# A change to a kernel

A Trainium2 kernel in raw Bass. Each change is traced through the code before it is run; then its result is given, and at the end why.

## The inputs

From the reference program:

~~~python
D_MODEL = 1024
BATCH = 1
SEQ = 512
DEPTH = 2
DEC_BATCH = 8
DEC_SEQ = 1
PAST_LEN = 2048
PAGE_SIZE = 128
N_EVEN = (DEPTH + 1) // 2
N_ODD = DEPTH // 2
D_FF = ((8 * D_MODEL // 3 + 127) // 128) * 128
RMS_EPS = 1e-6
ROPE_THETA = 10000.0
CHUNK = 128
Q_BLOCK = 128
RET_HEADS = 4
RET_DK = D_MODEL // 8
RET_DV = D_MODEL // 4
SSM_HEADS = 16
SSM_HEAD_DIM = 64
SSM_D_INNER = SSM_HEADS * SSM_HEAD_DIM
SSM_STATE = 64
SSM_GROUPS = 2
CONV_W = 4
CONV_DIM = SSM_D_INNER + 2 * SSM_GROUPS * SSM_STATE
HYB_IN = 2 * RET_HEADS * RET_DK + 2 * RET_HEADS * RET_DV + SSM_D_INNER + CONV_DIM + SSM_HEADS
HYB_MIX = RET_HEADS * RET_DV + SSM_D_INNER
MLA_HEADS = 16
Q_LORA = 512
KV_LORA = 256
QK_NOPE = 64
QK_ROPE = 32
V_DIM = 64
MLA_IN = Q_LORA + KV_LORA + QK_ROPE
MLA_SCALE = (QK_NOPE + QK_ROPE) ** -0.5
kernel_name = 'hybrid_retention_ssd_mla_macaron_step'
~~~

The reference program's inputs, by name, type and shape:

~~~text
x_prompt: float32 [1, 512, 1024]
x_sample: float32 [8, 1, 1024]
state_ret: float32 [1, 8, 4, 128, 256]
state_ssm: float32 [1, 8, 16, 64, 64]
state_conv: float32 [1, 8, 3, 1280]
cache_ckv: float32 [1, 160, 128, 256]
cache_krope: float32 [1, 160, 128, 32]
page_table: int32 [8, 16]
norm_ffn1: float32 [2, 1024]
ffn1_w_in: float32 [2, 1024, 5632]
ffn1_w_out: float32 [2, 2816, 1024]
norm_mix: float32 [2, 1024]
norm_ffn2: float32 [2, 1024]
ffn2_w_in: float32 [2, 1024, 5632]
ffn2_w_out: float32 [2, 2816, 1024]
hyb_w_in: float32 [1, 1024, 5392]
hyb_w_out: float32 [1, 2048, 1024]
hyb_conv_w: float32 [1, 4, 1280]
hyb_conv_b: float32 [1, 1280]
hyb_dt_bias: float32 [1, 16]
hyb_a_log: float32 [1, 16]
hyb_d_skip: float32 [1, 16]
hyb_norm_w: float32 [1, 1024]
mla_w_in: float32 [1, 1024, 800]
mla_q_norm_w: float32 [1, 512]
mla_kv_norm_w: float32 [1, 256]
mla_w_uq: float32 [1, 512, 1536]
mla_w_uk: float32 [1, 256, 16, 64]
mla_w_uv: float32 [1, 256, 16, 64]
mla_w_o: float32 [1, 1024, 1024]
final_norm_w: float32 [1024]
~~~

## The kernel

This version passes the check below. Parts that the changes do not touch are left out, as marked.

~~~python
import numpy as np
import concourse.bass as bass
from concourse import mybir
from contextlib import ExitStack
F32 = mybir.dt.float32
F32R = mybir.dt.float32r
I32 = mybir.dt.int32
ALU = mybir.AluOpType
ACT = mybir.ActivationFunctionType
AX = mybir.AxisListType
P = 128
D = 1024
KD = D // P
NP_ = 512
NS = 8
T = NP_ + NS
TH = T // 2
TQ = T // 4
NTT = NP_ // P
FF = 2816
KF = FF // P
# ... lines 22 to 25 left out
RH, RDK, RDV = 4, 128, 256
SH, SHD = 16, 64
CONV_W = 4
XBC = 10
MH, NOPE, ROPE, VD = 16, 64, 32, 64
QL, KVL = 512, 256
MLA_SCALE = (NOPE + ROPE) ** -0.5
NEG = -1e30
R = 4
CW = 4 * P
# ... lines 36 to 41 stand in the diff
V_COLS = 180
NORM_COL = [V_FFN1[0], V_MIX[0], V_FFN2[0], V_FFN1[1], V_MIX[1], V_FFN2[1], V_FINAL]
class Shared:
    pass
class Plan:
    def __init__(self):
        self.n, self.turns = 0, [0, 0]
        self.set_of, self.turn_of = {}, {}
        self.first, self.count = {}, {}
        self.chunks = []
        self.order = []
    def step(self, name, chunks=0, unused=0):
        s = self.n % 2
        self.set_of[name], self.turn_of[name] = s, self.turns[s]
        self.turns[s] += 1
        self.n += 1
        self.first[name], self.count[name] = len(self.chunks), chunks + unused
        for c in range(chunks):
            self.chunks.append((name, c == chunks - 1, True))
        for c in range(unused):
            self.chunks.append((name, False, False))
        self.order.append(name)
# ... lines 64 to 73 stand in the diff
        if ph in FFNS:
            ffn_steps(plan, ph)
        elif ph == "hyb":
            hyb_steps(plan)
        else:
            mla_steps(plan)
    plan.step("final stats")
    while len(plan.chunks) % R:
        plan.chunks.append(("pad", False, False))
    for _ in range(R):
        plan.chunks.append(("pad", False, False))
    return plan
STORES = {"hyb": 4, "mla": 2}
FFNS = ("a0", "b0", "a1", "b1")
PHASES = ("a0", "hyb", "b0", "a1", "mla", "b1")
# ... lines 89 to 96 left out
    for g, after in enumerate(("ssm xT0", "ssm xT1", "ssm prep")):
# ... lines 98 to 165 left out
def program(nc, io, phases=PHASES):
    plan = make_plan(phases)
    NCH = len(plan.chunks)
    BASE = SCRATCH + 128
    cursor = [BASE]
    def at(name, shape, offset, dtype=F32):
        return nc.alloc_sbuf_tensor_at(name, shape, dtype, offset=offset)
    def sb(name, shape, dtype=F32):
# ... lines 174 to 176 left out
    XT, _ = sb("residual", [P, KD, T])
    XHR, XH_OFF = sb("x_high", [P, KD, ROW], F32R)
    XLR, XL_OFF = sb("x_low", [P, KD, ROW], F32R)
    XH, XL = XHR[:, :, 0:T], XLR[:, :, 0:T]
    WRAW, _ = sb("w_raw", [P, R, CW])
    WH, WH_OFF = sb("w_high", [P, R, CW], F32R)
    WL, _ = sb("w_low", [P, R, CW], F32R)
    RSTD, RSTD_OFF = sb("rstd", [P, T])
    SQS, SQS_OFF = sb("square_sums", [P, T])
    cursor[0] += 4 * T
    SQT, SQT_OFF = sb("squares", [P, 2, T])
    VT, VT_OFF = sb("variance", [P, 4, TQ])
    GU, GU_OFF = sb("gate_up", [P, 2, 2, T])
    SGT, SG_OFF = sb("silu_gate", [P, 2, T])
    HT, HT_OFF = sb("hidden", [P, 2, T])
    PV, _ = sb("vectors", [P, V_COLS])
    CON, _ = sb("constants", [P, 5, P])
    REGION = cursor[0]
# ... lines 195 to 202 stand in the diff
    sem = lambda name: stack.enter_context(nc.semaphore(name))
    w_loaded = [sem(f"w_loaded{i}") for i in range(R)]
    w_high = sem("w_high_done")
    w_split = sem("w_split_done")
    w_used = sem("w_used")
    acc_full = [sem(f"acc_full{i}") for i in range(2)]
    acc_free = [sem(f"acc_free{i}") for i in range(2)]
# ... lines 210 to 214 left out
    xh_done, xl_done = sem("x_high_done"), sem("x_low_done")
    stats_full, spread_full = sem("norm_sums_full"), sem("rstd_spread")
    rcp_done, root_done, rstd_done = sem("rcp_done"), sem("root_done"), sem("rstd_done")
    silu_done, hid_done = sem("silu_done"), sem("hidden_done")
    hh_done, hl_done = sem("hidden_high_done"), sem("hidden_low_done")
    dve_seq, act_seq, pool_seq = sem("dve_seq"), sem("act_seq"), sem("pool_seq")
# ... lines 221 to 226 stand in the diff
        return PS[:, bank0(step):bank0(step) + banks, 0:TH]
    def halves(ap):
        return ap.rearrange("p (b t) -> p b t", b=2)
    def wait_full(eng, step, i=None):
        n = plan.turn_of[step] + 1
        eng.wait_ge(acc_full[plan.set_of[step]], n if i is None else n + i)
    def wait_free(eng, step, i=None):
        n = plan.turn_of[step] + 1
        eng.wait_ge(acc_free[plan.set_of[step]], n if i is None else n + i)
    def acquire(pe, step, i=None):
        n = plan.turn_of[step]
        if n:
            pe.wait_ge(acc_free[plan.set_of[step]], n if i is None else n + i)
    nn_of = {}
    for n, ph in enumerate(phases):
        nn_of[ph] = n
    NN = len(phases)
    norm_col = [NORM_COL[PHASES.index(ph)] for ph in phases] + [V_FINAL]
    ffn_index = {f: n for n, f in enumerate(ph for ph in phases if ph in FFNS)}
    def wait_stored(eng, f):
        n = nn_of[f]
        if n and phases[n - 1] in STORES:
            eng.wait_ge(out_stored, 16 * sum(STORES[ph] for ph in phases[:n] if ph in STORES))
    def slot_free(eng, n, i=None, used=0, split=0):
        if n < R:
            return
        step, last, real = plan.chunks[n - R]
        if not real:
            eng.wait_ge(w_split, n - R + 1 if i is None else split * i + (n - R + 1))
        elif last:
            wait_full(eng, step, i)
        else:
            k = plan.used_through(n - R)
            eng.wait_ge(w_used, k if i is None else used * i + k)
    def split_high(act, n, i=None, used=0, split=0, per_slot=0):
        slot = n % R
        k = 16 * (n // R + 1)
        act.wait_ge(w_loaded[slot], k if i is None else 16 * per_slot * i + k)
        slot_free(act, n, i, used, split)
        nc.scalar.activation(WH[:, slot, :], WRAW[:, slot, :], ACT.Copy).then_inc(w_high, 1)
    def split_low(dve, n, i=None, per=0):
        slot = n % R
        dve.wait_ge(w_high, n + 1 if i is None else per * i + (n + 1))
        nc.vector.tensor_tensor(WL[:, slot, :], WRAW[:, slot, :], WH[:, slot, :].bitcast(F32),
                                ALU.subtract).then_inc(w_split, 1)
    def gemm(pe, step, mtiles, ktiles, rhs, i=None, split=0, before_k=None, cols=TH):
        acquire(pe, step, i)
        first, b0 = plan.first[step], bank0(step)
        blocks = [(k, m) for k in range(ktiles) for m in range(mtiles)]
        for c in range((len(blocks) + 3) // 4):
            n = first + c
            slot = n % R
            for j, (k, m) in enumerate(blocks[4 * c:4 * c + 4]):
                if before_k and m == 0:
                    before_k(k)
                if j == 0:
                    pe.wait_ge(w_split, n + 1 if i is None else split * i + (n + 1))
                wh, wl = (w[:, slot, j * P:(j + 1) * P] for w in (WH, WL))
                xh, xl = rhs(k)
                for w, x, start, stop in ((wh, xh, k == 0, False), (wh, xl, False, False),
                                          (wl, xh, False, k == ktiles - 1)):
                    for half in range(2):
                        mm = nc.tensor.matmul(PS[:, b0 + 2 * m + half, 0:cols], w,
                                              x[:, half * cols:(half + 1) * cols], start=start, stop=stop)
            if 4 * c + 4 >= len(blocks):
# ... lines 292 to 297 stand in the diff
        terms = [SQS[:]]
        if nn == 0:
            terms = [SQ0[:, t, :] for t in range(KD)]
            pe.wait_ge(c_loaded, 16)
        if nn == NN:
            terms += [SQT[:, 0, :], SQT[:, 1, :]]
        b0 = bank0(step)
        for n, term in enumerate(terms):
            if nn == 0:
                pe.wait_ge(squares_done, n // 2 + 1)
            elif n:
# ... lines 309 to 311 left out
            for q in range(4):
                mm = nc.tensor.matmul(PS[32 * q:32 * q + 32, b0, TH:TH + TQ], ONES[:, 0:32], term[:, q * TQ:(q + 1) * TQ],
                                      start=n == 0, stop=n == len(terms) - 1)
        mm.then_inc(stats_full, 1)
    def pe_spread(pe, step, nn):
        pe.wait_ge(root_done, nn + 1)
        b0 = bank0(step)
# ... lines 319 to 324 left out
    def first_wait(pe, nn):
        return lambda k: pe.wait_ge(xl_done, KD * nn + k + 1)
    e = Shared()
    e.AFTER, e.GU, e.GU_OFF, e.IDENT, e.NEGM, e.ONES = AFTER, GU, GU_OFF, IDENT, NEGM, ONES
    e.PS, e.PV, e.REGION, e.RSTD, e.SQS_OFF, e.RSTD_OFF = PS, PV, REGION, RSTD, SQS_OFF, RSTD_OFF
    e.SQT_OFF, e.UPTO, e.VT_OFF, e.WH, e.WH_OFF, e.WL = SQT_OFF, UPTO, VT_OFF, WH, WH_OFF, WL
    e.XH, e.XH_OFF, e.XL, e.acc, e.acc_free = XH, XH_OFF, XL, acc, acc_free
    e.acc_full, e.acquire, e.at, e.bank0, e.first_wait = acc_full, acquire, at, bank0, first_wait
    e.gemm, e.halves, e.io, e.nc, e.nn_of = gemm, halves, io, nc, nn_of
    e.out_stored, e.pe_stats, e.phases, e.plan, e.sem = out_stored, pe_stats, phases, plan, sem
    e.w_split, e.w_used, e.wait_free, e.wait_full, e.x_rhs = w_split, w_used, wait_free, wait_full, x_rhs
# ... lines 336 to 338 left out
    block = stack.enter_context(nc.Block())
    @block.sync
    def _(sp):
        def chunk(n):
            if n >= R:
                sp.wait_ge(w_split, n + 1 - R)
            sp.dma_start(WRAW[:, n % R, :], io["weights"][n]).then_inc(w_loaded[n % R], 16)
        def weight_chunks(n0, n1):
            n0, n1 = max(n0, R), NCH if n1 is None else n1
# ... lines 348 to 350 left out
            if n1 // R - n0 // R > 1:
                with sp.Fori(n0 // R, n1 // R) as i:
                    for s in range(R):
                        sp.wait_ge(w_split, R * i + (s + 1 - R))
                        sp.dma_start(WRAW[:, s, :], io["weights"][bass.ds(R * i + s, 1)]
                                     .rearrange("a p n -> (a p) n")).then_inc(w_loaded[s], 16)
                n0 = n1 // R * R
            for n in range(n0, n1):
                chunk(n)
        sp.dma_start(XT[:, 0, :], io["x"][:, 0, :]).then_inc(x_first, 16)
        chunk(0)
        sp.dma_start(XT[:, 1, :], io["x"][:, 1, :]).then_inc(x_loaded[0], 16)
        for pair in range(1, 4):
            tiles = slice(2 * pair, 2 * pair + 2)
            sp.dma_start(XT[:, tiles, :], io["x"][:, tiles, :]).then_inc(x_loaded[pair], 16)
# ... lines 366 to 370 left out
        for t in range(KD):
            sp.wait_ge(y_done, t + 1)
            sp.dma_start(io["y"][:, t, :], XT[:, t, :]).then_inc(y_stored, 16)
        for s in range(R):
            sp.wait_ge(w_loaded[s], 16 * (NCH // R))
        sp.wait_ge(y_stored, 16 * KD)
    @block.tensor
    def _(pe):
        def ffn(f):
            nn = nn_of[f]
# ... lines 381 to 396 stand in the diff
            nc.tensor.matmul(PS[:, b, 0:256], WARM[:, 0:P], WARM[:], start=True, stop=True)
        for ph in phases:
            if ph in FFNS:
                ffn(ph)
            elif ph == "hyb":
                hy.pe(pe)
            else:
                ml.pe(pe)
        acquire(pe, "final stats")
        pe_stats(pe, "final stats", NN)
        pe_spread(pe, "final stats", NN)
    @block.scalar
    def _(act):
        ahead = [0]
        def splits(k):
            for _ in range(k):
                split_high(act, ahead[0])
                ahead[0] += 1
        def squares(nn, pair):
# ... lines 416 to 424 left out
            if nn == NN and pair == 3:
                for m in range(2):
                    act.wait_ge(last_done, m + 1)
                    nc.scalar.activation(SQT[:, m, :], XT[:, 6 + m, :], ACT.Square).then_inc(squares_done, 1)
            else:
                nc.scalar.activation(SQT[:], XT[:, 2 * pair:2 * pair + 2, :], ACT.Square).then_inc(squares_done, 1)
        def highs(nn, pair, tiles=range(2)):
            for m in tiles:
                t = 2 * pair + m
                nc.scalar.activation(XH[:, t, :], XT[:, t, :], ACT.Copy,
                                     scale=PV[:, norm_col[nn] + t:norm_col[nn] + t + 1]).then_inc(xh_done, 1)
# ... lines 436 to 493 stand in the diff
        act.wait_ge(v_loaded, 16)
        act.wait_ge(x_first, 16)
        highs(0, 0, range(1))
        splits(1)
        act.wait_ge(x_loaded[0], 16)
        highs(0, 0, range(1, 2))
# ... lines 500 to 506 left out
        env.splits, env.squares, env.highs, env.stats = splits, squares, highs, stats
# ... lines 508 to 516 left out
    def _(dve):
        ahead = [0]
        seq = [0]
        def splits(k):
            for _ in range(k):
                split_low(dve, ahead[0])
                ahead[0] += 1
# ... lines 524 to 527 left out
        def lows(nn, pair, tiles=range(2)):
            for m in tiles:
                t = 2 * pair + m
                dve.wait_ge(xh_done, KD * nn + t + 1)
                nc.vector.scalar_tensor_tensor(XL[:, t, :], XT[:, t, :],
                                               PV[:, norm_col[nn] + t:norm_col[nn] + t + 1],
                                               XH[:, t, :].bitcast(F32), ALU.mult,
                                               ALU.subtract).then_inc(xl_done, 1)
        def stats(step, nn):
            dve.wait_ge(stats_full, nn + 1)
            link(nc.vector.tensor_scalar(VT[:, 0, :], PS[:, bank0(step), TH:TH + TQ], 1.0 / D, EPS, ALU.mult, ALU.add))
            nc.vector.reciprocal(VT[:, 1, :], VT[:, 0, :]).then_inc(rcp_done, 1)
            if nn == NN:
                dve.wait_ge(spread_full, nn + 1)
            else:
# ... lines 543 to 570 stand in the diff
                for m in range(2):
                    x = halves(XT[:, 2 * pair + m, :])
                    ins = nc.vector.scalar_tensor_tensor(x, acc(step)[:, 2 * m:2 * m + 2, :], scale, x, ALU.mult, ALU.add)
                    ins.then_inc(acc_free[plan.set_of[step]] if m else last_done, 1)
                wait_free(dve, step)
                dve.sem_inc(last_done, 1)
                return
            x = XT[:, 2 * pair:2 * pair + 2, :].rearrange("p m (b t) -> p (m b) t", b=2)
            nc.vector.scalar_tensor_tensor(x, acc(step), scale, x, ALU.mult,
# ... lines 580 to 615 stand in the diff
        nc.vector.memset(WARM[:], 0.0).then_inc(table_set, 1)
        dve.wait_ge(v_loaded, 16)
        dve.wait_ge(x_first, 16)
        lows(0, 0, range(1))
        splits(1)
        dve.wait_ge(x_loaded[0], 16)
# ... lines 622 to 627 left out
        env.splits, env.lows, env.stats, env.residual, env.link, env.seq = splits, lows, stats, residual, link, seq
# ... lines 629 to 642 left out
    def _(pool):
        pool.dma_start(CON[:], io["constants"]).then_inc(c_loaded, 16)
        halves_added = [0]
        def norm_sums(nn):
            for pair in range(4):
# ... lines 648 to 651 left out
                if pair == 0:
                    nc.gpsimd.tensor_tensor(SQS[:], SQT[:, 0, :], SQT[:, 1, :], ALU.add).then_inc(squares_added, 1)
                else:
                    pool.wait_ge(squares_added, q - 4)
                    nc.gpsimd.tensor_tensor(SQS[:], SQS[:], SQT[:, 0, :], ALU.add).then_inc(sum_half, 1)
                    halves_added[0] += 1
                    pool.wait_ge(sum_half, halves_added[0])
                    nc.gpsimd.tensor_tensor(SQS[:], SQS[:], SQT[:, 1, :], ALU.add).then_inc(squares_added, 1)
# ... lines 660 to 662 left out
        for ph in phases:
            if ph in FFNS:
                norm_sums(nn_of[ph] + 1)
            elif ph == "hyb":
                hy.pool(pool, env)
            else:
# ... lines 669 to 678 stand in the diff
def single(w):
    k = w.shape[0]
    return w.reshape(k // 512, 4, P, P).transpose(0, 2, 1, 3).reshape(-1, P, CW)
def columns(v):
    return v.reshape(-1, P).T
def lay_out(q, phases=PHASES):
# ... lines 685 to 687 left out
    for ph in phases:
# ... lines 689 to 691 left out
        elif ph == "hyb":
            wi = a["hyb_w_in"][0]
            groups = pairs(wi[:, :5376]).reshape(21, 4, P, CW)
            groups = list(groups) + [single(np.concatenate([wi[:, 5376:], np.zeros((D, P - SH), f)], 1))]
# ... lines 696 to 735 left out
def hyb_parts(e):
    nc, io, plan, at, sem, PS = e.nc, e.io, e.plan, e.at, e.sem, e.PS
    REGION, ZONE = e.REGION, e.RSTD_OFF
    IDENT, ONES, UPTO, AFTER, NEGM, PV, RSTD = e.IDENT, e.ONES, e.UPTO, e.AFTER, e.NEGM, e.PV, e.RSTD
    acc, bank0, halves = e.acc, e.bank0, e.halves
    wait_full, wait_free, acquire = e.wait_full, e.wait_free, e.acquire
    full = lambda step: e.acc_full[plan.set_of[step]]
    free = lambda step: e.acc_free[plan.set_of[step]]
    nn = e.nn_of["hyb"]
    before = e.phases[nn - 1] if nn else None
    XH, XL = e.XH, e.XL
# ... lines 747 to 757 left out
    RAW = at("qk_unrotated", [P, 2, 2, T], REGION + 41600)
# ... lines 759 to 844 left out
    def pe(pe):
        def transposes(step, items, waits=()):
# ... lines 847 to 931 left out
            def out(h):
                t = h // 2
                return PS[64 * (h % 2):64 * (h % 2) + 64, b + h // 8, (t % 4) * P:(t % 4 + 1) * P]
# ... lines 935 to 983 left out
        def ret_values(h):
            step = ("ret O", h)
            acquire(pe, step)
            wait_free(pe, ("ret S", h))
# ... lines 988 to 1027 left out
        hin(16, before_k=e.first_wait(pe, nn))
        e.pe_stats(pe, ("hin", 16), nn)
        hin(21, before_k=e.spread_at(pe, 6, ("hin", 16), nn))
# ... lines 1031 to 1040 left out
        hin(18, before_k=dt_turns)
        hin(19, before_k=lambda k: pe.wait_ge(dtt_read, 1) if k == 0 else None)
# ... lines 1043 to 1045 left out
        hin(1, before_k=cumulative_logs)
# ... lines 1047 to 1120 left out
        def ret_sample_norm(k):
            if k != 6:
                return
            wait_free(pe, "ssm spread")
# ... lines 1125 to 1141 left out
        hin(11, before_k=ret_sample_norm)
# ... lines 1143 to 1155 left out
    def act(act, a):
        def conv_group(g, last=False):
# ... lines 1158 to 1161 left out
            for m in range(2):
# ... lines 1163 to 1165 left out
                nc.scalar.activation(CACC[:, m, 0:NP_], CR[:, 2 * (g % 2) + m, 0:NP_], ACT.Identity, bias=bias,
                                     scale=w0).then_inc(tap_done, 1)
# ... lines 1168 to 1186 left out
        def choices():
            eye = lambda r0, r1, c0, n, w: IDENT[r0:r1, c0:c0 + n].unsqueeze(2).broadcast_to([r1 - r0, n, w])
            for r0, r1, c0 in ((0, 96, 64), (96, P, 96)):
                nc.scalar.activation(CUR[r0:r1, :].rearrange("p (h i) -> p h i", h=SH), eye(r0, r1, c0, SH, P), ACT.Copy,
                                     scale=-1.0)
# ... lines 1192 to 1217 left out
        nc.scalar.activation(DE[:], DE[:], ACT.Exp, scale=-1.0).then_inc(dt_exp, 1)
# ... lines 1219 to 1235 left out
        step = "ssm prep"
# ... lines 1237 to 1268 left out
        step = "ret sT"
# ... lines 1270 to 1281 left out
        def y_squares(i):
# ... lines 1283 to 1285 left out
            if i == 2:
                wait_free(act, ("ret S", 3))
# ... lines 1288 to 1300 left out
        for h in range(RH):
# ... lines 1302 to 1314 left out
            if h == RH - 1:
                wait_free(act, ("ret O", 3))
# ... lines 1317 to 1332 left out
        for t in range(8):
# ... lines 1334 to 1336 left out
            nc.scalar.activation(YH[:, t, :], XS[:, t, :], ACT.Copy,
                                 scale=PV[:, V_HNORM + t:V_HNORM + t + 1]).then_inc(yh_done, 1)
# ... lines 1339 to 1343 left out
        for t in range(6):
# ... lines 1345 to 1347 left out
            nc.scalar.activation(XH[:, t, 0:NP_], OB[:, t, 0:NP_], ACT.Copy).then_inc(mh_done, 1)
# ... lines 1349 to 1351 left out
        nc.scalar.activation(XH[:, :, NP_:T], OB[:, :, NP_:T], ACT.Copy).then_inc(osh_done, 1)
        for t in range(6, 8):
            act.wait_ge(og_done, 2)
            nc.scalar.activation(XH[:, t, 0:NP_], OB[:, t, 0:NP_], ACT.Copy).then_inc(mh_done, 1)
        a.splits(1)
        for g in range(4):
            a.splits((2, 6, 6, 4)[g])
            if g == 3:
                for p in range(3):
                    act.wait_ge(e.w_used, plan.used_through(plan.first[("hout", 3)] + 4 + p))
# ... lines 1362 to 1367 left out
    def dve(dve, a):
# ... lines 1369 to 1395 left out
        def conv_samples():
# ... lines 1397 to 1402 left out
            nc.vector.tensor_tensor(SCV[:], SCV[:], TAP0[:], ALU.add).then_inc(scv_done, 1)
        def rotate(g, tiles=range(2)):
            wait_free(dve, ("hin", g))
            for m in tiles:
                t = 2 * g + m
                dst = (QT if t < 4 else KT)[:, t % 4, :]
                scale = 1.0 if t < 4 else RDK ** -0.5
                src = RAW[:, g % 2, m, :]
# ... lines 1411 to 1416 left out
                nc.vector.tensor_tensor(dst, dst, ROT[:, m, :], ALU.add).then_inc(rot_done, 1)
# ... lines 1418 to 1436 left out
        step = ("hin", 21)
# ... lines 1438 to 1452 left out
        nc.vector.tensor_tensor(DX[0:NS, NTT, :], PS[0:NS, b, 64:80], bias[0:NS], ALU.add).then_inc(dtt_read, 1)
# ... lines 1454 to 1501 left out
        step = "ssm prep"
# ... lines 1503 to 1669 left out
        step = "ret norm"
# ... lines 1671 to 1680 left out
        step = "ssm norm"
# ... lines 1682 to 1686 left out
        step = "ret spread"
# ... lines 1688 to 1699 left out
        step = "ssm spread"
# ... lines 1701 to 1863 left out
def mla_parts(e):
    nc, io, plan, at, sem, PS = e.nc, e.io, e.plan, e.at, e.sem, e.PS
    REGION, GU_OFF, ZONE = e.REGION, e.GU_OFF, e.RSTD_OFF
    IDENT, NEGM, ONES, PV, RSTD = e.IDENT, e.NEGM, e.ONES, e.PV, e.RSTD
    acc, bank0, halves = e.acc, e.bank0, e.halves
    wait_full, wait_free, acquire = e.wait_full, e.wait_free, e.acquire
    full = lambda step: e.acc_full[plan.set_of[step]]
    free = lambda step: e.acc_free[plan.set_of[step]]
    nn = e.nn_of["mla"]
    before = e.phases[nn - 1] if nn else None
    XH, XL = e.XH, e.XL
# ... lines 1875 to 1943 left out
    OT_TILES = [(0, 4), (4, 7), (7, 8)]
# ... lines 1945 to 1948 left out
    SA, SB = PS[:, bank0(("att S", 1)) + 3, :], PS[:, bank0(("att TO", 0)) + 3, :]
    rl_done, scaled = sem("row_rcp_done"), sem("probs_scaled")
# ... lines 1951 to 1959 left out
    def pe(pe):
        def transposes(step, items, waits=()):
# ... lines 1962 to 1973 left out
        step = "mla cnorm"
# ... lines 1975 to 1993 left out
        for g in range(8):
            e.gemm(pe, ("uq", g), 2, 4, lambda k: (XQH[:, k, :], XQL[:, k, :]),
                   before_k=latent_spread if g == 0 else None)
        step = "smp qlat"
# ... lines 1998 to 2066 left out
        for g in range(4):
            e.gemm(pe, ("uk", g), 2, 2, lambda k: (CKH[:, k, :], CKL[:, k, :]), cols=NP_ // 2,
                   before_k=(lambda k: pe.wait_ge(ck_done, k + 1)) if g == 0 else None)
        for g in range(2):
# ... lines 2071 to 2073 left out
            for ct in range(2):
                n = plan.first[step] + ct
                pe.wait_ge(e.w_split, n + 1)
                for tt in range(NTT):
                    kh, kl = (k[:, ct, tt * P:(tt + 1) * P] for k in (CKH, CKL))
                    wh, wl = e.WH[:, n % R, :], e.WL[:, n % R, :]
# ... lines 2080 to 2100 left out
        def values(h):
            m = h // 2 - 1
            lo, hi = PS[:, bank0(("att TO", h)) + 2, 256:512], SB[:, 256:512]
# ... lines 2104 to 2142 left out
        step = "smp T"
# ... lines 2144 to 2150 left out
        step = "smp O"
# ... lines 2152 to 2160 left out
        def wo_first():
            step = ("wo", 0)
            acquire(pe, step)
            b0 = bank0(step)
            for half in range(2):
                cols = slice(half * TH, (half + 1) * TH)
                if half:
                    pe.wait_ge(ol_done, 4)
                for k in range(KD):
                    n = plan.first[step] + k // 2
                    for m in range(2):
# ... lines 2172 to 2176 left out
                        wh, wl = (w[:, n % R, j * P:(j + 1) * P] for w in (e.WH, e.WL))
# ... lines 2178 to 2184 left out
    def act(act, a):
# ... lines 2186 to 2189 left out
        for g in range(2):
# ... lines 2191 to 2195 left out
            for m in range(2):
                t = 2 * g + m
                nc.scalar.activation(XQH[:, t, :], CQF[:, t, :], ACT.Copy,
                                     scale=PV[:, V_QNORM + t:V_QNORM + t + 1]).then_inc(xqh_done, 1)
# ... lines 2200 to 2215 left out
        step = "smp qlat"
# ... lines 2217 to 2261 left out
        def turned_high(v):
            t0, t1 = OT_TILES[v]
# ... lines 2264 to 2337 left out
        step = ("min", 3)
# ... lines 2339 to 2343 left out
        step = "mla cnorm"
# ... lines 2345 to 2455 left out
        step = "smp qT"
# ... lines 2457 to 2500 left out
        step = "smp T"
# ... lines 2502 to 2508 left out
        step = "smp O"
# ... lines 2510 to 2566 left out
    half = ROPE // 2
# ... lines 2568 to 2601 left out
    return tuple(np.ascontiguousarray(g) for g in got)
~~~

## The check

Each version is built for the chip and then run in the instruction-level simulator with its race detector on. The run must end, and the outputs must be finite and agree with the reference within bounds. A version can fail by a data race, a semaphore race, a deadlock, NaN or inf, wrong values, a read of memory that it has not written, or a refusal by the build. The simulator fills memory that was never written with NaN and refuses most reads of bytes that still belong to an earlier tile.

## Change 1, to the kernel above

~~~diff
--- before.py
+++ after.py
@@ -36,6 +36,32 @@
 BLOB = 2 * KVL + ROPE
 SCRATCH = 8192
 ROW = 576
+SECTIONS = ((0, 6), (6, 12), (12, 18), (18, 22))
+OUT_NAMES = ("out a", "out b", "out c", "out")
+PLAIN_GROUPS = (0, 1, 2, 3, 5)
+S_GROUPS = [g for g in range(KF) if g not in PLAIN_GROUPS]
+KFS = 12
+def ffn_order(f):
+    def inner(*groups):
+        return [(f, "in", g) for g in groups]
+    def out(section, g):
+        return [(f, OUT_NAMES[section], g)]
+    order = inner(0, 1, 2, 3, 4, 5)
+    for s in (0, 1):
+        a = SECTIONS[s + 1][0]
+        order += inner(a) + out(s, 0) + inner(a + 1, a + 2) + out(s, 1) + inner(a + 3) + out(s, 2)
+        order += inner(a + 4, a + 5) + out(s, 3)
+    for g in range(4):
+        order += inner(18 + g) + out(2, g)
+    return order + [(f, "out", g) for g in range(4)]
+def section_of(step):
+    if step[1] == "in":
+        return next(n for n, (lo, hi) in enumerate(SECTIONS) if lo <= step[2] < hi)
+    return OUT_NAMES.index(step[1])
+def hidden_tile(g):
+    n = section_of((None, "in", g))
+    return 6 * (n % 2) + g - SECTIONS[n][0]
+T_ORDER = (0, 2, 1, 3)
 V_FFN1, V_MIX, V_FFN2 = (0, 24), (8, 32), (16, 40)
 V_FINAL, V_CONVW, V_CONVB, V_DSKIP, V_HNORM, V_QNORM, V_KVNORM, V_DTB, V_ALOG, V_KEND = 48, 56, 96, 106, 114, 122, 126, 128, 144, 160
 V_SEL = 176
@@ -64,10 +90,9 @@
     def used_through(self, n):
         return sum(1 for _, last, used in self.chunks[:n + 1] if used and not last)
 def ffn_steps(plan, f):
-    for g in range(KF):
-        plan.step((f, "in", g), 4)
-    for g in range(4):
-        plan.step((f, "out", g), 11, 1)
+    for step in ffn_order(f):
+        lo, hi = SECTIONS[section_of(step)]
+        plan.step(step, 4 if step[1] == "in" else (hi - lo) // 2)
 def make_plan(phases):
     plan = Plan()
     for ph in phases:
@@ -195,8 +220,20 @@
     IDENT, ONES, UPTO, AFTER, NEGM = (CON[:, i, :] for i in range(5))
     WARM = at("warm_up", [P, 256], GU_OFF)
     HH_OFF = (REGION + 127) // 256 * 256 + 128
-    HH = at("hidden_high", [P, KF, ROW], HH_OFF, F32R)[:, :, 0:T]
-    HL = at("hidden_low", [P, KF, ROW], HH_OFF + (KF * ROW * 4 + 255) // 256 * 256, F32R)[:, :, 0:T]
+    HL_OFF = HH_OFF + KFS * ROW * 4
+    TM_OFF = HL_OFF + KFS * ROW * 4
+    SM_OFF = TM_OFF + 2 * 4 * 2 * ROW * 4
+    SR_OFF = SM_OFF + 2 * 3 * CW * 4
+    HH = at("hidden_high", [P, KFS, ROW], HH_OFF, F32R)[:, :, 0:T]
+    HL = at("hidden_low", [P, KFS, ROW], HL_OFF, F32R)[:, :, 0:T]
+    XG = at("x_scaled", [P, KD, T], HH_OFF + 4 * ROW * 4)
+    TR = at("x_sums", [P, 4, 2, T], HL_OFF + 4 * ROW * 4)
+    TMH = at("x_sums_high", [P, 4, 2, ROW], TM_OFF, F32R)[:, :, :, 0:T]
+    TML = at("x_sums_low", [P, 4, 2, ROW], TM_OFF + 4 * 2 * ROW * 4, F32R)[:, :, :, 0:T]
+    SMH = at("w_sums_high", [P, 3, CW], SM_OFF, F32R)
+    SML = at("w_sums_low", [P, 3, CW], SM_OFF + 3 * CW * 4, F32R)
+    SR = at("w_sums", [P, 2, CW], SR_OFF)
+    XU = at("partial_products", [P, 3, TH], SQT_OFF)
     SQ0 = at("first_squares", [P, KD, T], REGION + (2 * KF - KD) * T * 4)
     PS = nc.alloc_psum_tensor("psum", [P, 8, 512], F32)
     stack = ExitStack()
@@ -221,6 +258,10 @@
     out_stored = sem("outputs_stored")
     y_done, y_stored = sem("y_done"), sem("y_stored")
     last_done = sem("last_residual_done")
+    x_scaled, x_summed = sem("x_scaled_or_sum_high_done"), sem("x_sum_or_sum_low_done")
+    s_sum, s_high, s_low = sem("w_sums_done"), sem("w_sums_high_done"), sem("w_sums_low_done")
+    product_done, copied = sem("product_5_6_3_done"), sem("product_1_5_6_copied")
+    evicted = sem("up_half_gate_added_scaled")
     def bank0(step):
         return 4 * plan.set_of[step]
     def acc(step, banks=4):
@@ -292,6 +333,44 @@
                 mm.then_inc(acc_full[plan.set_of[step]], 1)
             else:
                 mm.then_inc(w_used, 1)
+    def s_index(step):
+        return len(S_GROUPS) * ffn_index[step[0]] + S_GROUPS.index(step[2])
+    def kind(step):
+        return "O" if step[1] != "in" else "P" if step[2] in PLAIN_GROUPS else "S"
+    def strassen(pe, step):
+        acquire(pe, step)
+        n, b0, j = plan.first[step], bank0(step), s_index(step)
+        zb, yb, xb = b0, b0 + 1, b0 + 2
+        def ring(c):
+            pe.wait_ge(w_split, n + c + 1)
+            return WH[:, (n + c) % R, :], WL[:, (n + c) % R, :]
+        def sums(s):
+            pe.wait_ge(s_low, 3 * j + s + 1)
+            return SMH[:, s, :], SML[:, s, :]
+        def block(r, half):
+            cols = slice(half * TH, (half + 1) * TH)
+            return lambda kp: (XH[:, 2 * kp + r, cols], XL[:, 2 * kp + r, cols])
+        def tsum(t):
+            cols = lambda kp: slice(kp % 2 * TH, (kp % 2 + 1) * TH)
+            return lambda kp: (TMH[:, t, kp // 2, cols(kp)], TML[:, t, kp // 2, cols(kp)])
+        def product(bank, w, rhs, fresh):
+            for kp in range(4):
+                wh, wl = (v[:, kp * P:(kp + 1) * P] for v in w)
+                xh, xl = rhs(kp)
+                nc.tensor.matmul(PS[:, bank, 0:TH], wh, xh, start=fresh and kp == 0, stop=False, skip_group_check=True)
+                nc.tensor.matmul(PS[:, bank, 0:TH], wh, xl, start=False, stop=False, skip_group_check=True)
+                mm = nc.tensor.matmul(PS[:, bank, 0:TH], wl, xh, start=False, stop=kp == 3, skip_group_check=True)
+            return mm
+        product(xb, ring(0), block(0, 0), True).then_inc(w_used, 1)
+        product(yb, sums(0), tsum(0), True).then_inc(product_done, 1)
+        pe.wait_ge(copied, 3 * j + 1)
+        product(xb, sums(1), tsum(1), False).then_inc(product_done, 1)
+        product(zb, ring(1), block(1, 0), True).then_inc(w_used, 1)
+        pe.wait_ge(copied, 3 * j + 3)
+        product(xb, ring(2), tsum(2), False).then_inc(w_used, 1)
+        product(yb, sums(2), block(1, 1), False).then_inc(product_done, 1)
+        pe.wait_ge(evicted, 3 * j + 1)
+        product(xb, ring(3), tsum(3), False).then_inc(acc_full[plan.set_of[step]], 1)
     def x_rhs(k):
         return XH[:, k, :], XL[:, k, :]
     def pe_stats(pe, step, nn):
@@ -381,16 +460,22 @@
             gemm(pe, (f, "in", 0), 2, KD, x_rhs, before_k=first_wait(pe, nn))
             pe_stats(pe, (f, "in", 0), nn)
             gemm(pe, (f, "in", 1), 2, KD, x_rhs, before_k=spread_at(pe, 3, (f, "in", 0), nn))
-            with pe.Fori(0, (KF - 2) // 2) as i:
-                for g in (2, 3):
-                    gemm(pe, (f, "in", g), 2, KD, x_rhs, i, 8)
-            done = KF * (ffn_index[f] + 1)
-            h_rhs = lambda k: (HH[:, k, :], HL[:, k, :])
-            for g in (0, 1):
-                gemm(pe, (f, "out", g), 2, KF, h_rhs,
-                     before_k=(lambda k: pe.wait_ge(hl_done, done - KF + k + 1)) if g == 0 else None)
-            for g in (2, 3):
-                gemm(pe, (f, "out", g), 2, KF, h_rhs)
+            order = ffn_order(f)
+            pe_steps(order[2:])
+        def pe_steps(steps):
+            for step in steps:
+                f = step[0]
+                if kind(step) == "P":
+                    gemm(pe, step, 2, KD, x_rhs)
+                elif kind(step) == "S":
+                    if step[2] == S_GROUPS[0]:
+                        pe.wait_ge(x_summed, 8 * (ffn_index[f] + 1))
+                    strassen(pe, step)
+                else:
+                    lo, hi = SECTIONS[section_of(step)]
+                    t0, n0 = hidden_tile(lo), KF * ffn_index[f] + lo
+                    gemm(pe, step, 2, hi - lo, lambda k: (HH[:, t0 + k, :], HL[:, t0 + k, :]),
+                         before_k=(lambda k: pe.wait_ge(hl_done, n0 + k + 1)) if step[2] == 0 else None)
         pe.wait_ge(table_set, 2)
         b = bank0((phases[0], "in", 1)) if phases[0] in FFNS else 4
         for _ in range(6):
@@ -436,58 +521,131 @@
         def roots(nn):
             act.wait_ge(rcp_done, nn + 1)
             nc.scalar.activation(VT[:, 2, :], VT[:, 1, :], ACT.Sqrt).then_inc(root_done, 1)
-        def stats(step, nn):
-            roots(nn)
+        def spread(step, nn):
             act.wait_ge(spread_full, nn + 1)
             b0 = bank0(step)
             nc.scalar.activation(RSTD[:].rearrange("p (q t) -> p q t", q=4), PS[:, b0:b0 + 4, TH:TH + TQ],
                                  ACT.Copy).then_inc(rstd_done, 1)
-        def silu(f, g, i=None):
-            wait_free(act, (f, "in", g), i)
+        def stats(step, nn):
+            roots(nn)
+            spread(step, nn)
+        def silu(step):
+            f, _, g = step
+            if kind(step) == "S":
+                act.wait_ge(evicted, 3 * s_index(step) + 3)
+            else:
+                wait_free(act, step)
             nc.scalar.activation(SGT[:, g % 2, :], GU[:, g % 2, 0, :], ACT.Silu).then_inc(silu_done, 1)
-        def hidden_high(f, g, i=None):
-            n = KF * ffn_index[f] + g + 1
-            act.wait_ge(hid_done, n if i is None else 2 * i + n)
-            out = HH[:, g, :] if i is None else HH[:, bass.ds(2 * i + g, 1), :]
-            src = HT[:, g % 2, :] if i is None else HT[:, g % 2:g % 2 + 1, :]
-            nc.scalar.activation(out, src, ACT.Copy).then_inc(hh_done, 1)
+        def hidden_high(step):
+            f, _, g = step
+            act.wait_ge(hid_done, KF * ffn_index[f] + g + 1)
+            nc.scalar.activation(HH[:, hidden_tile(g), :], HT[:, g % 2, :], ACT.Copy).then_inc(hh_done, 1)
+        def scaled(f, tiles):
+            for t in tiles:
+                c = norm_col[nn_of[f]] + t
+                nc.scalar.activation(XG[:, t, :], XT[:, t, :], ACT.Copy, scale=PV[:, c:c + 1]).then_inc(x_scaled, 1)
+        def t_highs(f, *turns):
+            for turn in turns:
+                t = T_ORDER[turn]
+                act.wait_ge(x_summed, 8 * ffn_index[f] + turn + 1)
+                nc.scalar.activation(TMH[:, t], TR[:, t], ACT.Copy).then_inc(x_scaled, 1)
+        def copy_product1(step):
+            act.wait_ge(w_used, plan.used_through(plan.first[step]))
+            nc.scalar.activation(XU[:, 0, :], PS[:, bank0(step) + 2, 0:TH], ACT.Copy).then_inc(copied, 1)
+        def copy_product5(step):
+            act.wait_ge(product_done, 3 * s_index(step) + 1)
+            nc.scalar.activation(XU[:, 2, :], PS[:, bank0(step) + 1, 0:TH], ACT.Copy).then_inc(copied, 1)
+        def copy_products16(step):
+            act.wait_ge(product_done, 3 * s_index(step) + 2)
+            nc.scalar.activation(XU[:, 1, :], PS[:, bank0(step) + 2, 0:TH], ACT.Copy).then_inc(copied, 1)
+        def sum_high(step, s):
+            act.wait_ge(s_sum, 4 * s_index(step) + (1, 2, 4)[s])
+            nc.scalar.activation(SMH[:, s, :], SR[:, (0, 1, 1)[s], :], ACT.Copy).then_inc(s_high, 1)
+        def split_a21(step):
+            act.wait_ge(s_sum, 4 * s_index(step) + 3)
+            splits(1)
+        def during_s(prev, cur, nxt):
+            late = kind(prev) == "S"
+            if late:
+                splits(1)
+                silu(prev)
+                copy_product1(cur)
+                split_a21(cur)
+                hidden_high(prev)
+                copy_product5(cur)
+                splits(1)
+                copy_products16(cur)
+                sum_high(cur, 2)
+                splits(3)
+                return
+            splits(1)
+            copy_product1(cur)
+            splits(1)
+            if kind(prev) == "P":
+                silu(prev)
+            copy_product5(cur)
+            if kind(prev) == "P":
+                hidden_high(prev)
+            copy_products16(cur)
+            if kind(nxt) == "S":
+                sum_high(nxt, 0)
+                sum_high(nxt, 1)
+            else:
+                splits(3 if kind(nxt) == "P" else 2)
+        def during_plain(prev, cur, nxt):
+            if kind(cur) == "P" and prev:
+                splits(1)
+            if prev:
+                silu(prev)
+            splits(1)
+            if prev:
+                hidden_high(prev)
+            sum_high(nxt, 0)
+            sum_high(nxt, 1)
+            splits(1)
+            sum_high(nxt, 2)
+            split_a21(nxt)
         def ffn(f):
             nn = nn_of[f]
-            for g in (0, 1):
+            order = ffn_order(f)
+            for g in range(3):
+                step = order[g]
                 splits(2 if g else 4)
                 if g == 0:
-                    stats((f, "in", 0), nn)
-                silu(f, g)
+                    roots(nn)
+                    wait_stored(act, f)
+                    scaled(f, range(0, 4))
+                    spread(step, nn)
+                    scaled(f, range(4, 8))
+                if g == 1:
+                    t_highs(f, 0, 1)
+                silu(step)
                 if g:
                     splits(1)
-                else:
-                    wait_stored(act, f)
-                hidden_high(f, g)
+                if g == 1:
+                    t_highs(f, 2)
+                hidden_high(step)
                 if g:
                     splits(1)
-            base = ahead[0]
-            with act.Fori(0, (KF - 2) // 2) as i:
-                for g in (2, 3):
-                    n = base + 4 * (g - 2)
-                    go = lambda m: split_high(act, m, i, 6, 8, 2)
-                    go(n)
-                    go(n + 1)
-                    silu(f, g, i)
-                    go(n + 2)
-                    hidden_high(f, g, i)
-                    go(n + 3)
-            ahead[0] += 4 * (KF - 2)
+                if g == 1:
+                    t_highs(f, 3)
+            during_plain(None, order[3], order[4])
+            for n in range(4, len(order) - 5):
+                (during_s if kind(order[n]) == "S" else during_plain)(*order[n - 1:n + 2])
+            silu(order[-6])
+            splits(2)
+            hidden_high(order[-6])
+            splits(2)
             for g in range(4):
-                splits(10)
+                splits(1)
                 if nn + 1 < NN or g < 3:
                     wait_free(act, (f, "out", g))
                 squares(nn + 1, g)
                 if nn + 1 < NN:
                     splits(1)
                     highs(nn + 1, g)
+                elif g < 3:
                     splits(1)
-                elif g < 3:
-                    splits(2)
         act.dma_start(PV[:], io["vectors"]).then_inc(v_loaded, 16)
         act.wait_ge(table_set, 1)
         nc.scalar.activation(VT[:, 1, 0:1], VT[:, 0, 0:1], ACT.Copy)
@@ -543,28 +701,141 @@
                 dve.wait_ge(rstd_done, nn + 1)
         def rstd4():
             return halves(RSTD[:]).unsqueeze(1).broadcast_to([P, 2, 2, TH])
-        def gate_up(f, g, i=None):
-            step = (f, "in", g)
-            wait_full(dve, step, i)
+        def gate_up(step):
+            g = step[2]
+            wait_full(dve, step)
             out = GU[:, g % 2].rearrange("p m (b t) -> p (m b) t", b=2)
             for m in range(2):
                 ins = nc.vector.tensor_tensor(out[:, 2 * m:2 * m + 2, :], acc(step)[:, 2 * m:2 * m + 2, :],
                                               halves(RSTD[:]), ALU.mult)
             ins.then_inc(acc_free[plan.set_of[step]], 1)
-        def product(f, g, i=None):
-            n = KF * ffn_index[f] + g + 1
-            dve.wait_ge(silu_done, n if i is None else 2 * i + n)
+        def up_second(step):
+            j = s_index(step)
+            out = GU[:, step[2] % 2, 1, TH:T]
+            dve.wait_ge(w_used, plan.used_through(plan.first[step] + 2))
+            dve.wait_ge(copied, 3 * j + 2)
+            nc.vector.tensor_tensor(out, PS[:, bank0(step) + 2, 0:TH], XU[:, 2, :], ALU.add).then_inc(evicted, 1)
+            dve.wait_ge(evicted, 3 * j + 1)
+            nc.vector.tensor_tensor(out, out, RSTD[:, TH:T], ALU.mult)
+        def gate(step):
+            j = s_index(step)
+            out = GU[:, step[2] % 2, 0, :]
+            dve.wait_ge(product_done, 3 * j + 3)
+            dve.wait_ge(copied, 3 * j + 3)
+            nc.vector.tensor_tensor(halves(out), acc(step)[:, 0:2, :], XU[:, 0:2, :], ALU.add).then_inc(evicted, 1)
+            dve.wait_ge(evicted, 3 * j + 2)
+            nc.vector.tensor_tensor(out, out, RSTD[:], ALU.mult).then_inc(evicted, 1)
+        def up_first(step):
+            wait_full(dve, step)
+            nc.vector.tensor_tensor(GU[:, step[2] % 2, 1, 0:TH], PS[:, bank0(step) + 2, 0:TH], RSTD[:, 0:TH],
+                                    ALU.mult).then_inc(acc_free[plan.set_of[step]], 1)
+        def product(step):
+            f, _, g = step
+            if kind(step) == "S":
+                wait_free(dve, step)
+            dve.wait_ge(silu_done, KF * ffn_index[f] + g + 1)
             nc.vector.tensor_tensor(HT[:, g % 2, :], SGT[:, g % 2, :], GU[:, g % 2, 1, :],
                                     ALU.mult).then_inc(hid_done, 1)
-        def hidden_low(f, g, i=None):
-            n = KF * ffn_index[f] + g + 1
-            dve.wait_ge(hh_done, n if i is None else 2 * i + n)
-            if i is None:
-                out, hi, src = HL[:, g, :], HH[:, g, :], HT[:, g % 2, :]
+        def hidden_low(step):
+            f, _, g = step
+            dve.wait_ge(hh_done, KF * ffn_index[f] + g + 1)
+            t = hidden_tile(g)
+            nc.vector.tensor_tensor(HL[:, t, :], HT[:, g % 2, :], HH[:, t, :].bitcast(F32),
+                                    ALU.subtract).then_inc(hl_done, 1)
+        def t_sums(f):
+            n = 8 * ffn_index[f]
+            b11, b12 = XG[:, 0:KD:2, 0:TH], XG[:, 0:KD:2, TH:T]
+            b21, b22 = XG[:, 1:KD:2, 0:TH], XG[:, 1:KD:2, TH:T]
+            t1, t2, t3, t4 = (TR[:, t].rearrange("p a (b t) -> p (a b) t", b=2) for t in range(4))
+            dve.wait_ge(x_scaled, 12 * ffn_index[f] + KD)
+            nc.vector.tensor_tensor(t1, b12, b11, ALU.subtract).then_inc(x_summed, 1)
+            nc.vector.tensor_tensor(t3, b12, b22, ALU.subtract).then_inc(x_summed, 1)
+            dve.wait_ge(x_summed, n + 1)
+            nc.vector.tensor_tensor(t2, b22, t1, ALU.subtract).then_inc(x_summed, 1)
+            dve.wait_ge(x_summed, n + 3)
+            nc.vector.tensor_tensor(t4, b21, t2, ALU.subtract).then_inc(x_summed, 1)
+        def t_lows(f, *turns):
+            for turn in turns:
+                t = T_ORDER[turn]
+                dve.wait_ge(x_scaled, 12 * ffn_index[f] + KD + turn + 1)
+                nc.vector.tensor_tensor(TML[:, t], TR[:, t], TMH[:, t].bitcast(F32), ALU.subtract).then_inc(x_summed, 1)
+        def sum_low(step, s):
+            dve.wait_ge(s_high, 3 * s_index(step) + s + 1)
+            nc.vector.tensor_tensor(SML[:, s, :], SR[:, (0, 1, 1)[s], :], SMH[:, s, :].bitcast(F32),
+                                    ALU.subtract).then_inc(s_low, 1)
+        def raw(step, c):
+            n = plan.first[step] + c
+            dve.wait_ge(w_loaded[n % R], 16 * (n // R + 1))
+            return WRAW[:, n % R, :]
+        def sums123(step):
+            j = s_index(step)
+            a21, a22 = raw(step, 2), raw(step, 3)
+            nc.vector.tensor_tensor(SR[:, 0, :], a21, a22, ALU.add).then_inc(s_sum, 1)
+            a11 = raw(step, 0)
+            dve.wait_ge(s_sum, 4 * j + 1)
+            nc.vector.tensor_tensor(SR[:, 1, :], SR[:, 0, :], a11, ALU.subtract).then_inc(s_sum, 1)
+            nc.vector.tensor_tensor(a21, a21, a11, ALU.subtract).then_inc(s_sum, 1)
+        def sum4(step):
+            a12 = raw(step, 1)
+            nc.vector.tensor_tensor(SR[:, 1, :], a12, SR[:, 1, :], ALU.subtract).then_inc(s_sum, 1)
+        def during_s(prev, cur, nxt):
+            late = kind(prev) == "S"
+            if late:
+                up_first(prev)
+                sum4(cur)
+                splits(1)
+                product(prev)
+                splits(1)
+                hidden_low(prev)
+                splits(1)
+                sum_low(cur, 2)
+                splits(2)
+                up_second(cur)
+                splits(1)
+                gate(cur)
+                return
+            splits(1)
+            if kind(prev) == "P":
+                gate_up(prev)
             else:
-                tile = bass.ds(2 * i + g, 1)
-                out, hi, src = HL[:, tile, :], HH[:, tile, :], HT[:, g % 2:g % 2 + 1, :]
-            nc.vector.tensor_tensor(out, src, hi.bitcast(F32), ALU.subtract).then_inc(hl_done, 1)
+                residual(prev, prev[2], 0.5)
+            if kind(nxt) == "S":
+                if kind(prev) == "P":
+                    product(prev)
+                    hidden_low(prev)
+                sums123(nxt)
+                splits(1)
+                sum_low(nxt, 0)
+                up_second(cur)
+                sum_low(nxt, 1)
+                gate(cur)
+                return
+            splits(1)
+            if kind(prev) == "P":
+                product(prev)
+                hidden_low(prev)
+            splits(1)
+            up_second(cur)
+            splits(1)
+            gate(cur)
+            if kind(nxt) == "P":
+                up_first(cur)
+                splits(1)
+        def during_plain(prev, cur, nxt):
+            if prev:
+                if kind(cur) == "O":
+                    up_first(prev)
+                product(prev)
+            sums123(nxt)
+            splits(1)
+            if prev:
+                hidden_low(prev)
+            sum_low(nxt, 0)
+            sum_low(nxt, 1)
+            sum4(nxt)
+            splits(1)
+            sum_low(nxt, 2)
+            splits(1)
         def residual(step, pair, scale):
             wait_full(dve, step)
             if step == (phases[-1], "out", 3):
@@ -580,36 +851,41 @@
                                            ALU.add).then_inc(acc_free[plan.set_of[step]], 1)
         def ffn(f):
             nn = nn_of[f]
-            for g in (0, 1):
+            order = ffn_order(f)
+            for g in range(3):
+                step = order[g]
                 splits(2 if g else 4)
                 if g == 0:
-                    stats((f, "in", 0), nn)
-                gate_up(f, g)
+                    stats(step, nn)
+                gate_up(step)
+                if g == 1:
+                    t_lows(f, 0, 1)
                 if g:
                     splits(1)
-                product(f, g)
+                product(step)
                 if g:
                     splits(1)
                 else:
                     wait_stored(dve, f)
-                hidden_low(f, g)
-            base = ahead[0]
-            with dve.Fori(0, (KF - 2) // 2) as i:
-                for g in (2, 3):
-                    n = base + 4 * (g - 2)
-                    split_low(dve, n, i, 8)
-                    split_low(dve, n + 1, i, 8)
-                    gate_up(f, g, i)
-                    split_low(dve, n + 2, i, 8)
-                    product(f, g, i)
-                    split_low(dve, n + 3, i, 8)
-                    hidden_low(f, g, i)
-            ahead[0] += 4 * (KF - 2)
+                hidden_low(step)
+                if g == 0:
+                    t_sums(f)
+                if g == 1:
+                    t_lows(f, 2, 3)
+            during_plain(None, order[3], order[4])
+            for n in range(4, len(order) - 5):
+                (during_s if kind(order[n]) == "S" else during_plain)(*order[n - 1:n + 2])
+            up_first(order[-6])
+            product(order[-6])
+            splits(2)
+            hidden_low(order[-6])
+            splits(2)
+            residual(order[-5], 3, 0.5)
             for g in range(4):
-                splits(10)
+                splits(1)
                 residual((f, "out", g), g, 0.5)
                 if nn + 1 < NN or g < 3:
-                    splits(2)
+                    splits(1)
                 if nn + 1 < NN:
                     lows(nn + 1, g)
         nc.vector.memset(VT[:, 0, 0:1], 0.0).then_inc(table_set, 1)
@@ -669,10 +945,18 @@
                 ml.pool(pool, env)
     stack.close()
 def ffn_chunks(w_in, w_out):
-    a = w_in.reshape(4, 2, P, 2, KF, P).transpose(4, 0, 2, 1, 3, 5).reshape(-1, P, CW)
+    v = w_in.reshape(4, 2, P, 2, KF, P)
+    plain = v.transpose(4, 0, 2, 1, 3, 5).reshape(KF, -1, P, CW)
+    blocks = v.transpose(4, 3, 1, 2, 0, 5).reshape(KF, -1, P, CW)
     b = w_out.reshape(11, 2, P, 4, 2, P).transpose(3, 0, 2, 1, 4, 5).reshape(4, 11, P, CW)
-    b = np.concatenate([b, np.zeros((4, 1, P, CW), b.dtype)], 1).reshape(-1, P, CW)
-    return [a, b]
+    out = []
+    for _, name, g in ffn_order(None):
+        if name == "in":
+            out.append(blocks[g] if g in S_GROUPS else plain[g])
+        else:
+            lo, hi = SECTIONS[OUT_NAMES.index(name)]
+            out.append(b[g, lo // 2:hi // 2])
+    return out
 def pairs(w):
     k, n = w.shape
     return w.reshape(k // 256, 2, P, n // 256, 2, P).transpose(3, 0, 2, 1, 4, 5).reshape(-1, P, CW)
~~~

### Trace

1. Hunks in order.
- Constants: sections (0,6),(6,12),(12,18),(18,22); groups 0,1,2,3,5 are plain ("P"), the other 17 are Strassen ("S"); the hidden ring has 12 tiles.
- `ffn_steps`: 4 chunks per inner step, 3, 3, 3 or 2 per output step.
- Buffers: HH/HL shrink; XG, TR, TMH/TML, SMH/SML, SR and XU are new.
- Semaphores: `x_scaled`, `x_summed`, `s_sum`, `s_high`, `s_low`, `product_done`, `copied`, `evicted`.
- PE: `strassen` on banks b0, b0+1, b0+2, and `pe_steps`.
- ScalarE: copies, sum highs, new split schedule (`during_s`, `during_plain`).
- VectorE: sums, evictions, new split schedule; `sums123` rewrites a weight chunk in place.
- Host: `ffn_chunks` lays weights out in the new order.

2. Space. From 8320: XT 16640, XH+XL 36864, three weight rings 24576, RSTD 2080, SQS with its gap 4160, SQT 4160, VT 2080, GU 8320, SGT and HT 8320, PV 720, CON 2560. REGION is about 118800, padding in `sb` not shown, so HH_OFF = 118912. HH+HL 55296, TM 36864, SM 12288 and SR 4096 end at 227456. The Trainium skill's SBUF page gives 229376 active bytes per partition; 1920 remain. The page's about 208 KiB is what 224 KiB leaves after a 16 KiB scratch; `SCRATCH` here is 8192, so that smaller figure is not the bound applied here. It closes on this sum.

3. Aliases. XG covers HH bytes 9216 to 25856, inside tiles 4 to 11; TR does the same in HL. Could hidden tile 4 overwrite them early? Groups 0 to 3 use tiles 0 to 3. Group 4 is written after VectorE has run `t_sums` and `t_lows`, and after `t_highs` earlier on ScalarE, through `hid_done` and `hh_done`. XU (3120 bytes) lies in SQT (4160 bytes), whose square sums are consumed before the norm statistics. These close.

4. Hidden ring. Group 12 reuses tile 0. Its product waits for accumulators that PE fills after ("out a",3), the last reader of section 0, and matmuls complete in program order. Group 18 reuses tile 6 after ("out b",3). These close.

5. PSUM in `strassen`. The second write of xb waits `copied` 3j+1; the third waits `copied` 3j+3; the last waits `evicted` 3j+1, after `up_second` has read xb. yb is restarted with stop/accumulate only after `copy_product5`, since `copied` 3j+3 follows 3j+2 on ScalarE. `gate` waits `product_done` 3j+3 before reading zb and yb. No two engines meet in one bank here.

6. Which chunk does each split touch? `ring(2)` must be A21−A11, made in place:
`nc.vector.tensor_tensor(a21, a21, a11, ALU.subtract).then_inc(s_sum, 1)`.
This is the third increment for that step. ScalarE's guard is `split_a21`: `act.wait_ge(s_sum, 4 * s_index(step) + 3)` then `splits(1)`. `splits` names no chunk; it takes `ahead[0]`. So the guarded call must fall on chunk 2 of the S step or on an earlier chunk, before any unguarded call has taken chunk 2.

7. Lead. The opening splits are partly left out. With a lead of 4 chunks, in0 to in2 add 12 on each engine. In `during_plain(None, in3, in4)` ScalarE then splits in4 c0, c1, and `split_a21` takes c2. VectorE also makes 3. The guard fits.

8. Next, `during_s(in3, in4, in5)`. ScalarE: `splits(1)`, `splits(1)`, and `splits(3 if kind(nxt) == "P" else 2)` with in5 plain, so 5: in4 c3 and in5 c0 to c3. VectorE: four single splits plus the one after `up_first(cur)`, also 5. Both have finished in5.

9. Next, `during_plain(in4, in5, in6)`. VectorE makes 3 splits: in6 c0, c1, c2. ScalarE has an additional line, `if kind(cur) == "P" and prev: splits(1)`, which is true here. Its sequence is:
- `splits(1)`: in6 c0
- `silu(in4)`, `splits(1)`: in6 c1
- `hidden_high(in4)`, `sum_high` 0 and 1, the latter waiting `s_sum` ≥ 4j+2
- `splits(1)`: in6 c2
- `sum_high` 2, then `split_a21`: in6 c3.

10. Does the unseen lead rescue this? From in4's c2 to in6's c2 is 4+4 = 8 chunks. From one guarded split to the next ScalarE makes 5+3+1 = 9. With in4's guard on c2, in6's lands on c3. The passing distance elsewhere is right: in6 to in7 spans 4+3 = 7, and ScalarE makes 4 then 1, 1 and the guarded one. So the offset starts at in5 and persists in this block.

11. Is the unguarded c2 split ordered some other way? `split_high` waits `w_loaded[slot]` and `slot_free`. The latter waits `w_used` for in5 c2, which PE reaches from splits made in step 8. Neither depends on VectorE's third sum. The last relevant wait on ScalarE is `s_sum` 4j+2, with j=1 the value 6; the in-place write gives 7. So ScalarE's read of `WRAW[:, slot, :]` and VectorE's write of the same 2048 bytes per partition run unordered. VectorE issues that write directly after its second sum, just when ScalarE is released to run `sum_high` 1 and then the split.

12. Could the run stop before that? In6 c0 and c1 need in5 c0 and c1 used; in5's chunks are split and its bank set was freed by `gate_up(in3)`. `silu(in4)` waits for `gate(in4)`, already ahead on VectorE. In6 c2 and c3 load once in5 c2 and c3 are split, which happened in step 8. No cycle precedes the race.

13. Value effect: if ScalarE reads the old A21, WL = new − old high, so high plus low stays near the new value, with a less accurate low part. Wrong values are weaker than the race.

14. Later places. in7's `during_plain` repeats the fault: c1, c2 unguarded, `split_a21` on c3. In the late `during_s(in7, in8, ...)` the leading `splits(1)` is c2, though there the intervening `sum_high` waits come from the previous step. ScalarE stays one chunk ahead into the hybrid phase, much of which is left out, so a later hang cannot be excluded, but it would come after.

15. Forecast: a data race on the weight ring in the first feed-forward, at in5/in6, present on every schedule because no wait orders the pair. A hang from the surplus split, or wrong values, rank behind it.

Verdict before the run: it fails with a data race (chance of passing: 6 in 100).

### Result

The version failed with a data race.

~~~text
RaceCondition: Single-core race (core 0)
READ(w_raw_52) without proper synchronization with prior op WRITE(w_raw_52) which is DVE instruction #76, but this READ is only synchronized with DVE instructions through #75.
Prior Instruction I-24039 : DVE TensorTensor out=[dt.float32@w_raw_52_set+1024:[[2048, 128], [1, 512]]] in=[dt.float32@w_raw_52_set+1024:[[2048, 128], [1, 512]], dt.float32@w_raw_52_set:[[2048, 128], [1, 512]]] op=AluOpType.subtract  update:S[w_sums_done]++1
Current Instruction I-19848 : ACT Activation wait:S[w_used]>=18 out=[dt.float32r@w_high_53_set+1024:[[2048, 128], [1, 512]]] in=[dt.float32@w_raw_52_set+1024:[[2048, 128], [1, 512]], 0, 1, 0] func=ActivationFunctionType.Copy  update:S[w_high_done]++1
~~~

## Trying a fix

Steps 9 to 11 found this: `S[w_used]>=18` marks in6's c2, in slot 2 (`+1024`). The subtract is DVE instruction #76; ScalarE's read is ordered only through #75. A repair must drop the surplus split, since in5 is already complete on both engines.

~~~diff
--- before.py
+++ after.py
@@ -594,6 +594,4 @@
                 splits(3 if kind(nxt) == "P" else 2)
         def during_plain(prev, cur, nxt):
-            if kind(cur) == "P" and prev:
-                splits(1)
             if prev:
                 silu(prev)
~~~

From in4's c2 to in6's c2 ScalarE now makes 5 and 3 splits, the 8 chunks required, so `split_a21` guards the rewritten chunk. Later calls keep equal counts on both engines, 4 and 3 around an output step, and 5 and 7 across in7 and in8. The order of waits shows no cycle. What remains is the left-out hybrid and MLA code, which may rest on the old layout, and the numeric bounds. Chance of passing: 88 in 100.

The patched version passed the check.

The pass confirms, in the simulator, that dropping the surplus split puts ScalarE's read of the rewritten chunk behind the write, through the wait in `split_a21`; the patched version was not run on a chip. The patch cures the fault, adds no wait and gives up nothing of the change. The forecast's "5 and 7 across in7 and in8" is false: both engines make 2 splits in in7's call and 6 in in8's. No printed line shows another place to mend.

## Why change 1 failed

The rule comes from the code: `splits(1)` takes whichever chunk `ahead[0]` names, so a guard before it protects A21 only if no earlier call has already split that chunk. In the printed code before the change only the weight DMA wrote `WRAW`, under `w_loaded` and `w_split`.

The skill's overview says engines run in parallel and unsynchronised access to the same memory is a real hazard. A chip could therefore split the old or a mixed A21 into `WH`.

The trace in hindsight. Steps 9 to 11 decided it and hold; the message agrees in slot, order and semaphore value.

Step 7 rested on a lead of 4 whose opening splits are partly left out; the message settles that the unguarded read is chunk 26. Step 12's claim that nothing blocks earlier is borne out, since the race was reported.

Step 14's repeats in in7 and in8 are absent in the patched version because the offset is gone. The hang that step 14 left open did not occur in the patched version; for the failing version neither it nor step 13's value effect was run to an answer.

To carry over. When a guarded call advances a shared counter instead of naming its chunk, count the calls per step on that engine and confirm that the guarded call, or one after it, is the one that takes the protected chunk in each step kind, including the rare case where one branch adds a call.
